# A change to a kernel

A Trainium2 kernel in raw Bass. Each change is traced through the code before it is run; then its result is given, and at the end why.

## The inputs

From the reference program:

~~~python
D_MODEL = 1024
BATCH = 1
SEQ = 512
DEPTH = 1
CHUNK = 64
MEM_LEN = 256
EPS = 1e-6
NEG = -1e30
FOX_HEAD_DIM = 64
D_FOX = 3 * D_MODEL // 4
FOX_HEADS = D_FOX // FOX_HEAD_DIM
Q_BLOCK = 128
D_S5 = 3 * D_MODEL // 4
S5_GROUP = 16
S5_GROUPS = D_S5 // S5_GROUP
S5_STATE = 64
D_MEM = D_MODEL // 2
MEM_HEADS = 4
MEM_HEAD_DIM = D_MEM // MEM_HEADS
N_BRANCH = 3
IN_SIZES = (D_FOX, D_FOX, D_FOX, FOX_HEADS, D_FOX,
            D_S5, D_S5,
            D_MEM, D_MEM,
            N_BRANCH * D_MODEL)
N_IN = sum(IN_SIZES)
DEPTH_2 = 2
HEAD_DIM = 64
A_Q_HEADS = 8
A_KV_HEADS = 2
B_GROUPS = ((128, 1), (512, 4), (2048, 16))
B_HEADS = 4
N_B = len(B_GROUPS)
D_FF = 4 * D_MODEL
GRID_W = 64
ROPE_THETA = 10000.0
A_Q_W = A_Q_HEADS * HEAD_DIM
A_KV_W = A_KV_HEADS * HEAD_DIM
B_W = B_HEADS * HEAD_DIM
IN_SIZES_2 = [A_Q_W, A_KV_W, A_KV_W] + [B_W] * (3 * N_B) + [D_MODEL, D_MODEL]
IN_W = sum(IN_SIZES_2)
IN_SPLITS = [int(v) for v in np.cumsum(IN_SIZES_2)[:-1]]
def setup_inputs(seed=0):
    out = dict(first_inputs(seed))
    for name, value in second_inputs(seed + 1).items():
        if name != "x":
            out[name + "_2"] = value
    return out
def setup_inputs(seed=0):
    import zlib
    import numpy as np
    out = dict(_drawn_inputs(seed))
    spreads = {}
    factors = {'g_norm': 8.0,
     'g_mem_norm': 8.0,
     'g_final': 2.84,
     'b_merge': 8.0,
     'lam_re': 64.0,
     'lam_im': 64.0,
     'log_step': 64.0,
     's5_b_re': 64.0,
     's5_b_im': 64.0,
     's5_c_re': 64.0,
     's5_c_im': 64.0,
     'b_glu': 8.0,
     'g_mix_2': 5.105,
     'q_norm_a_2': 8.0,
     'k_norm_a_2': 8.0,
     'q_norm_b_2': 8.0,
     'k_norm_b_2': 8.0}
    for name, (base, spread) in spreads.items():
        noise = np.random.default_rng([zlib.crc32(name.encode()), seed]).standard_normal(out[name].shape)
        drawn = base * np.exp(spread * noise) if base else spread * noise
        out[name] = __import__('jax').numpy.asarray(drawn.astype(out[name].dtype))
    for name, factor in factors.items():
        out[name] = (out[name] * factor).astype(out[name].dtype)
    return out
~~~

## The kernel

This version passes the check below. Parts that the changes do not touch are left out, as marked.

~~~python
import math
import numpy as np
import concourse.bass as bass
from concourse import mybir
F32 = mybir.dt.float32
F32R = mybir.dt.float32r
I32 = mybir.dt.int32
ALU = mybir.AluOpType
ACT = mybir.ActivationFunctionType
AX_X = mybir.AxisListType.X
P = 128
SEQ = 512
TT = SEQ // P
D = 1024
KD = D // P
EPS = 1e-6
NEG = -1e30
SLOTS = 3
# ... lines 19 to 21 left out
FOX_H, FOX_D, D_FOX = 12, 64, 768
# ... lines 23 to 26 left out
PARTS = G5 // G6
MEM, MEM_H, MEM_D = 256, 4, 128
O_Q, O_K, O_V, O_F, O_GF, O_U, O_GS, O_QM, O_GM, O_GL = (
# ... lines 30 to 44 left out
        self.sem = sem
# ... lines 46 to 48 left out
        self.K = K
# ... lines 50 to 72 left out
class Kit:
# ... lines 74 to 103 left out
    def slot(self, i):
# ... lines 105 to 139 left out
def load_weights(K, sp):
    for i, (src, _, _, _) in enumerate(K.slabs):
# ... lines 142 to 150 left out
        if len(src) == 1:
            sp.dma_start(K.slot(i), src[0]).then_inc(landed, 16)
        else:
            for s, part in enumerate(src):
                rows = slice(s * HD, (s + 1) * HD) if s < 2 else slice(0, P)
                blocks = slice(0, 4) if s < 2 else slice(4, 6)
                sp.dma_start(K.slot(i)[rows, blocks, :], part).then_inc(landed, 16)
def split_weights(K, pool):
    nc = K.nc
    hi_done, lo_done = K.sig("half_high"), K.sig("half_split")
    for j in range(len(K.half_at)):
# ... lines 162 to 166 left out
        raw = K.slot(i)[:, 2 * c:2 * c + 2, :] if i in K.deep else K.slot(i)[:, :, c * P:(c + 1) * P]
# ... lines 168 to 175 left out
def plan_slabs(K, T):
    halves = 0
    landed = [0] * SLOTS
    K.first = {}
    def add(name, w, rows, col0, cols, split=True, part=None, pairs=False, width=SLAB_W, below=None):
        nonlocal halves
        for c in range(0, cols, width):
            if part is not None and c // width != part:
                continue
            n = min(width, cols - c)
            cols_of = w[rows[0]:rows[1], col0 + c:col0 + c + n]
            if pairs:
                half = (rows[1] - rows[0]) // 2
                ap = [cols_of[s * half:(s + 1) * half].rearrange("(k d) n -> d k n", d=HD) for s in range(2)]
            else:
                ap = [cols_of.rearrange("(k p) n -> p k n", p=P)]
            deep = (rows[1] - rows[0]) // P
            if below is not None:
                ap.append(below[0][0:below[1], col0 + c:col0 + c + n].rearrange("(k p) n -> p k n", p=P))
                deep += below[1] // P
            slot = len(K.slabs) % SLOTS
            landed[slot] += len(ap)
            K.landings[len(K.slabs)] = landed[slot]
            K.first.setdefault(name, len(K.slabs))
            if split:
                K.half_of[len(K.slabs)] = halves
                K.position[(len(K.slabs), 0)], K.position[(len(K.slabs), 1)] = halves, halves + 1
                halves += 2
                if width == SEQ:
                    K.deep.add(len(K.slabs))
            K.slabs.append((ap, deep, n, split))
    K.ada_after = {}
    K.ada_order = []
    K.ada_slab = {}
# ... lines 210 to 215 left out
        last = len(K.slabs) - 1
        key = (last, 1) if K.slabs[last][3] else (last, None)
        K.ada_after[key] = len(K.slabs)
        K.ada_slab[len(K.slabs)] = (l, i)
        K.ada_order.append((l, i))
        K.done[len(K.slabs)] = (K.sig("ada_scaled").sem, l * 24 + i + 1)
        add(f"ada{l}{i}", T["w_ada_2"][l], (0, D), 0, 6 * D, False, part=i)
    w = T["w_in"][0]
    dm = (0, D)
# ... lines 225 to 233 stand in the diff
            ada(0)
    add("gf", w, dm, O_GF, 768)
    add("qm", w, dm, O_QM, 512)
    for i in range(2):
        add("mk", T["w_mem_kv"][0], dm, 0, 512, False, part=i)
        ada(0)
    for i in range(2):
        add("mv", T["w_mem_kv"][0], dm, 512, 512, False, part=i)
        if i < 1:
            ada(0)
    add("gm", w, dm, O_GM, 512)
    for mp in range(4):
        for b, (pw, rows) in enumerate((("w_proj_fox", 768), ("w_proj_s5", 768), ("w_proj_mem", 512))):
            add(f"merge{mp}{b}g", w, dm, O_GL + D * b, D, part=mp)
# ... lines 248 to 252 left out
    for i in range(4):
        add("out", T["w_out"][0], dm, 0, D, part=i)
        if i == 1:
            ada(0)
    for l in range(LAYERS):
# ... lines 258 to 261 left out
        for mp in range(4):
            add(f"m{l}{mp}ga", w2, dm, 3072, D, part=mp)
            add(f"m{l}{mp}gb", w2, dm, 4096, D, part=mp)
        for mp in range(4):
            add(f"m{l}{mp}p", T["w_branch_a_2"][l], (0, 512), 0, D, part=mp, pairs=True, below=(T["w_branch_b_2"][l], 256))
        for i in range(4):
            add(f"out{l}", T["w_out_2"][l], dm, 0, D, part=i)
            if l == 0 and i < 3:
                ada(0)
        for what, kg in FF_ORDER:
            for c in range(4):
                if what == 1:
                    add(f"ff1{l}{kg}{c}", T["w_ff1_2"][l], dm, 0, FF, part=4 * kg + c)
# ... lines 275 to 280 left out
    K.half_at = {h: key for key, h in K.position.items()}
    if n_ada != [24, 24] or K.ada_order != sorted(K.ada_order):
        raise ValueError(f"slabs of ada: {n_ada}")
def ada_scale(K, e, slab):
    l, i = K.ada_slab[slab]
    n = l * 24 + i
    w = K.slot(slab)
    K.slab_here(e, slab)
    for k in range(KD):
        ins = K.nc.scalar.activation(w[:, k, :], w[:, k, :], ACT.Copy, scale=K.c_act[:, k:k + 1])
    ins.then_inc(K.sig("ada_products").sem, 1)
def ada_add(K, e, slab):
# ... lines 293 to 297 left out
    K.nc.vector.tensor_reduce(K.ada_acc[:, n % 2, :], K.slot(slab).rearrange("p k n -> p n k"), AX_X, ALU.add
# ... lines 299 to 315 left out
def tiles_stage(K, tiles, banks, act=None, dve=None, act_on=None, after=None, entry=None, arriving=None, tensor_entry=None, act_lead=4,
                also=None, ahead=None, ada_bank=7, late=None, entry_at=None, waits=None, ada_lead=2, ada_lag=3):
    nc, ps = K.nc, K.ps
    made, taken, between = (K.sig(s) for s in ("tile_made", "tile_taken", "act_to_dve"))
    m0, t0, b0 = made.total, taken.total, between.total
    after = after or {}
# ... lines 322 to 346 left out
    with K.stage(entry, arriving[2] if arriving else tensor_entry) as block:
        @block.tensor
        def _(pe):
# ... lines 350 to 360 left out
            first = 0
            if arriving is not None:
                first = 2
# ... lines 364 to 372 left out
            for n, t in enumerate(tiles):
                if n < first:
# ... lines 375 to 434 left out
        K.close(scalar=between)
    n_ada = sum(len(x) for x in ada.values())
    K.sig("ada_taken").total += n_ada
    K.close(tensor=made, vector=taken)
    if n_ada:
        K.close(ada=K.sig("ada_taken"))
class Stream:
    def __init__(self, K, tiles, banks, take, arriving=None, also=None):
        self.K, self.tiles, self.banks, self.take_one = K, tiles, banks, take
# ... lines 444 to 455 left out
        K = self.K
# ... lines 457 to 476 left out
    def take(self, e, upto):
        while (self.took + 1) * self.size <= upto:
            n = self.took
            e.wait_ge(self.made.sem, self.m0 + n + 1)
            self.take_one(e, n, self.K.ps[:, self.banks[n], :]).then_inc(self.taken.sem, 1)
            self.took += 1
            if self.also is not None:
                self.also(e, n)
def products(bank, rows, cols, pairs, key):
    return [(bank, rows, cols, a, b, key, i == 0, i == len(pairs) - 1) for i, (a, b) in enumerate(pairs)]
def column_tiles(K, slab0, n_tiles, kt, rhs, n=SEQ, bank=0):
    out = []
    for m in range(n_tiles):
        s = slab0
        for _ in range(m // 2):
            s = K.next_slab(s)
        c = (m % 2) * P
        if K.slabs[s][3]:
            hi, lo = K.half(s, m % 2)
            rh, rl = rhs
            pairs = [p for k in range(kt) for p in ((hi[:, k, :], rh[:, k, 0:n]), (hi[:, k, :], rl[:, k, 0:n]),
                                                    (lo[:, k, :], rh[:, k, 0:n]))]
            out.append(products(bank, P, (0, n), pairs, (s, m % 2)))
        else:
            w = K.slot(s)
            out.append(products(bank, P, (0, n), [(w[:, k, c:c + P], rhs[:, k, 0:n]) for k in range(kt)], (s, None)))
    return out
# ... lines 504 to 513 left out
def add_square(K, e, x, n, sq):
    if n == 0:
        return K.nc.vector.tensor_tensor(K.sums, x, x, ALU.mult)
    ins = K.nc.vector.tensor_tensor(sq, x, x, ALU.mult)
# ... lines 518 to 520 left out
    return K.nc.vector.tensor_tensor(K.sums, K.sums, sq, ALU.add)
def norm_stage(K, src, gain, dst, shift, sums, last, twice=None, banks=(7, 6, 1)):
    nc, v, ps = K.nc, K.nc.vector, K.ps
    first, second, third = banks
# ... lines 525 to 534 left out
    tiles, outer = K.sig("tile_taken"), K.sig("outer_normed")
# ... lines 536 to 540 left out
    with K.stage(tensor_entry={}) as block:
        @block.tensor
        def _(pe):
# ... lines 544 to 581 left out
            spread_root(first, 4).then_inc(spread.sem, 1)
# ... lines 583 to 588 left out
        def _(e):
            e.wait_ge(turned.sem, t0 + 1)
            if twice is not None:
                nc.scalar.activation(nar[:, 3, :], ps[:, 2:6, 0], ACT.Sqrt, bias=K.eps_squared, scale=1.0 / D
                                     ).then_inc(root.sem, 1)
                e.wait_ge(turned.sem, t0 + 2)
                nc.scalar.activation(nar[:, 0, 2:4], ps[:, 6:8, 0], ACT.Sqrt, bias=K.eps[:, 0:1], scale=1.0 / D)
                nc.scalar.activation(nar[:, 0, 0:2], ps[:, 0:2, 0], ACT.Sqrt, bias=K.eps[:, 0:1], scale=1.0 / D
                                     ).then_inc(root.sem, 1)
            else:
                nc.scalar.activation(nar[:, 3, :], ps[:, 2:6, 0], ACT.Sqrt, bias=K.eps[:, 0:1], scale=1.0 / D
                                     ).then_inc(root.sem, 1)
            def round_up(k):
                e.wait_ge(scaled.sem, s0 + k + 1)
                nc.scalar.activation(dst[0][:, k, :], tmp[:, k % 2, :], ACT.Identity, bias=shift[:, k:k + 1]
                                     ).then_inc(high.sem, 1)
            for k in range(KD):
                round_up(k)
                if k == 1 and twice is not None:
                    e.wait_ge(spread.sem, w0 + 2)
                    nc.scalar.activation(outer_rstd[:, :], ps[:, second, :], ACT.Copy).then_inc(copied.sem, 1)
        @block.vector
        def _(e):
# ... lines 612 to 616 left out
            def low_part(k):
                e.wait_ge(high.sem, h0 + k + 1)
                v.scalar_tensor_tensor(dst[1][:, k, :], tmp[:, k % 2, :], shift[:, k:k + 1], dst[0][:, k, :].bitcast(F32),
                                       ALU.add, ALU.subtract).then_inc(low.sem, 1)
            e.wait_ge(spread.sem, w0 + 1)
            for k in range(KD):
                if k >= 2:
                    e.wait_ge(low.sem, l0 + k - 1)
                v.scalar_tensor_tensor(tmp[:, k % 2, :], src[:, k, :], gain[:, k:k + 1],
                                       ps[:, first, :], ALU.mult, ALU.mult).then_inc(scaled.sem, 1)
# ... lines 627 to 644 left out
    K.close(tensor=spread)
    before = dict(K.last)
    K.close(scalar=high, vector=low)
    if twice is not None:
        outer.total += 1
        K.close(vector=outer)
    return low, l0, before, 1
def attention_stage(K, steps, probs, turned, first_slab, stream=None, paces=None):
    nc, ps = K.nc, K.ps
# ... lines 654 to 705 left out
    with K.stage() as block:
# ... lines 707 to 769 left out
        def _(e):
            for i in range(U + LAG + 1):
                if stream is not None:
                    stream.take(e, paces[i])
# ... lines 774 to 784 left out
                if stream is not None:
                    stream.take(e, paces[i + 1] if GROUPS == 1 else (paces[i] + paces[i + 1]) // 2)
                j = i - LAG
                if 0 <= j < U:
# ... lines 789 to 791 left out
                    if GROUPS == 1:
                        e.wait_ge(T.sem, t0 + j + 1)
                        nc.scalar.activation(turned[j % T_BUFS][:, :, 0:w], t_pair(w), ACT.Copy).then_inc(C.sem, 1)
                    else:
                        flat = turned[j % T_BUFS].rearrange("p u n -> p (u n)")
                        for k in range(GROUPS):
                            g = GROUPS * j + k
                            e.wait_ge(T.sem, t0 + g + 1)
                            nc.scalar.activation(flat[:, 512 * k:512 * k + 512], ps[:, 4 + jobs[(j, k)] % 2, :], ACT.Copy
                                                 ).then_inc(C.sem, 1)
                if stream is not None and i == U + LAG:
                    stream.take(e, paces[-1])
        @block.vector
        def _(e):
            for i in range(U + LAG + 2):
# ... lines 807 to 814 left out
                if i < U:
# ... lines 816 to 823 left out
                    if st["bias"] is not None:
                        for u in range(2):
                            x = nc.vector.tensor_tensor_reduce(
                                out=s_view(i, u, w), in0=s_view(i, u, w), in1=st["bias"](u), scale=1.0, scalar=-3e38,
# ... lines 828 to 852 left out
    K.close(tensor=V, scalar=C, vector=N)
def wide_attention_stage(K, steps, probs, turned, stream, paces):
    nc, ps = K.nc, K.ps
# ... lines 856 to 863 left out
    with K.stage() as block:
# ... lines 865 to 904 left out
        def _(e):
            for i in range(U + 1):
                j = i - 1
                if j >= 0:
# ... lines 909 to 911 left out
                    for k in range(3):
                        e.wait_ge(T.sem, t0 + 3 * j + k + 1)
                        nc.scalar.activation(flat[:, 512 * k:512 * k + 512], ps[:, 4 + k % 2, :], ACT.Copy
# ... lines 915 to 922 left out
                stream.take(e, paces[i][0])
            stream.take(e, paces[U][2])
        @block.vector
        def _(e):
            for i in range(U + 1):
# ... lines 928 to 935 left out
                if i < U:
                    st = steps[i]
                    e.wait_ge(S.sem, s0 + i + 1)
                    for u in range(2):
                        x = nc.vector.tensor_tensor_reduce(
                            out=scores_of(u), in0=scores_of(u), in1=st["bias"](u), scale=1.0, scalar=-3e38,
# ... lines 942 to 954 left out
    K.close(tensor=V, scalar=C, vector=N)
# ... lines 956 to 982 left out
def s5_stages(K, T, arriving):
# ... lines 984 to 1025 left out
    staged = R("staged", [P, 4, SEQ], 89600)
    flog = K.xT[0:FOX_H, 6, :]
    qA = R("qA", [P, FOX_H // 2, SEQ], 0)
    kA = R("kA", [P, FOX_H // 2, SEQ], 12288)
    forget = R("forget", [P, 3, 2, SEQ], 24576)
    memn = R("memn", [P, 2, D], 36864)
    vS = R("vS", [P, TT, D_FOX], 49152)
# ... lines 1033 to 1038 left out
    K.fox = dict(qA=qA, kA=kA, vS=vS, forget=forget, causal=causal, memn=memn, here=here, load_forget=load_forget)
    bb1, bb2 = B1, B2
    ps = K.ps
    loaded, ready, turned, acted = (K.sig(s) for s in ("s5_loaded", "s5_ready", "s5_turned", "s5_acted"))
    spread = K.sig("log_step_spread")
    def load_parameters(sp):
        sp.wait_ge(K.sig("x_turned").sem, KD)
        sp.wait_ge(K.sig("x_squared").sem, TT)
        sp.dma_start(lamn[:, 0, 0:P5], T["lam_re"][0]).then_inc(loaded.sem, 16)
        sp.dma_start(lamn[:, 0, P5:P], T["lam_re"][0]).then_inc(loaded.sem, 16)
        sp.dma_start(lamn[:, 1, 0:P5], T["lam_im"][0]).then_inc(loaded.sem, 16)
        sp.dma_start(lamn[:, 1, P5:P], T["lam_im"][0]).then_inc(loaded.sem, 16)
        sp.dma_start(lscol[:, :], T["log_step"].rearrange("l g -> g l")).then_inc(loaded.sem, 16)
        sp.dma_start(B1[0:P5, :, :], T["s5_b_re"][0].rearrange("g p h -> p g h")).then_inc(loaded.sem, 16)
        sp.dma_start(B1[P5:P, :, :], T["s5_b_im"][0].rearrange("g p h -> p g h")).then_inc(loaded.sem, 16)
        sp.dma_start(crow[:, :, 0:P5], T["s5_c_re"][0].rearrange("(t g) h p -> (g h) t p", t=6)).then_inc(loaded.sem, 16)
# ... lines 1055 to 1073 stand in the diff
                                        ps.rearrange("p (c s) -> p s c", s=CH), ACT.Copy)
        if n < Q_N:
            if n == GS_N:
                e.wait_ge(xa.sem, 16)
            return nc.scalar.activation(K.gate[:, n - GS_N, :], ps, ACT.Copy)
# ... lines 1079 to 1088 stand in the diff
                e.wait_ge(away[x].sem, 16 * aways[x])
        rows = staged[:, slot:slot + 2, :].rearrange("p a n -> p (a n)")
        return nc.scalar.activation(rows[:, t * SLAB_W:(t + 1) * SLAB_W], ps[:, 0:SLAB_W], ACT.Copy)
    def also(e, n):
# ... lines 1093 to 1105 stand in the diff
                        staged[:, slot:slot + 2, :].rearrange("p a n -> p (a n)").rearrange("p (t n) -> p t n", t=TT)
                        ).then_inc(away[slot].sem, 16)
            aways[slot] += 1
    stream = Stream(K, tiles, [6 + n % 2 for n in range(len(tiles))], take, arriving, also)
    END = 24 * len(tiles)
# ... lines 1111 to 1118 stand in the diff
        "bk_turned", "toeplitz_made", "drive_made", "y_made"))
    (bkT_copied, pad_copied, sines, drive_swapped, scan_swapped, y_copied) = (K.sig(s) for s in (
        "bkT_copied", "toeplitz_copied", "sines_made", "drive_swapped", "scan_swapped", "y_copied"))
    laid, cosines = K.sig("toeplitz_laid"), K.sig("cosines_made")
    sm, ln, fr, qb, gelu = (K.sig(s) for s in ("forget_summed", "forget_ln", "forget_rows", "fox_loaded", "y_gelu"))
    u_back = [K.sig(f"u_back{n}") for n in range(2)]
    y_out = [K.sig(f"y_out{n}") for n in range(2)]
    y_back = [K.sig(f"y_back{n}") for n in range(2)]
    su_g = K.scratch_u.rearrange("(g h) (s c) -> h g s c", h=H5, s=CH)
    sy_g = K.scratch_y.rearrange("(g h) (s c) -> h g s c", h=H5, s=CH)
# ... lines 1129 to 1146 left out
    def next_turn(sp, n):
        sp.wait_ge(y_made.sem, n + 1)
        if n + 2 < PARTS:
            load_u(sp, n + 2)
        if n >= 1:
            load_y(sp, n - 1)
        store_y(sp, n)
    def spread_forget(sp):
        sp.wait_ge(sm.sem, 1)
        sp.dma_start(K.scratch_f, fw[:, 4, :]).then_inc(fr.sem, 16)
        sp.dma_start(causal[:, :], T["const_causal"]).then_inc(fr.sem, 16)
        sp.wait_ge(fr.sem, 32)
        for m in range(3):
# ... lines 1160 to 1166 stand in the diff
    K.sync_turns.setdefault(K.first["glu_z2"] + 1, []).append(spread_forget)
    before = dict(K.last)
    part = lambda n: slice(n * G6, (n + 1) * G6)
    shape2 = [P, G6, NC5]
    with K.stage(before, arriving[2]) as block:
        @block.tensor
        def _(pe):
            stream.feed(pe, 48)
            pe.wait_ge(loaded.sem, 16 * 9)
# ... lines 1176 to 1190 left out
            def turn_part(n):
                stream.feed(pe, turn_at[n])
# ... lines 1193 to 1198 left out
            def pad_part(n):
                stream.feed(pe, pad_at[n])
# ... lines 1201 to 1209 left out
            for n in range(PARTS):
# ... lines 1211 to 1218 left out
                if n + 1 < PARTS:
                    turn_part(n + 1)
                    pad_part(n + 1)
                stream.feed(pe, out_at[n])
# ... lines 1223 to 1229 left out
                    ins = nc.tensor.matmul(out, W[n % 2][:, g, 1:CH + 1, :], H[:, g, :], start=False, stop=True)
                ins.then_inc(y_made.sem, 1)
            stream.feed(pe, END)
        @block.scalar
        def _(e):
            e.dma_start(K.scratch_x.rearrange("(t p) n -> p t n", p=P), K.xT[:, :, :]).then_inc(xa.sem, 16)
            stream.take(e, 144)
            e.wait_ge(ready.sem, 3)
            nc.scalar.activation(tB[:, :, :], tE[:, :, :], ACT.Sin, scale=-TURN).then_inc(acted.sem, 1)
            nc.scalar.activation(tC[:, :, :], tE[:, :, :], ACT.Sin, scale=0.5 * TURN).then_inc(acted.sem, 1)
            stream.take(e, START - 24)
            def copy_turned(n):
                e.wait_ge(bk_turned.sem, n + 1)
                if n >= 1:
                    e.wait_ge(drive_made.sem, n)
                nc.scalar.activation(BkT[:, :, :], ps[:, 2:4, :].rearrange("p b n -> p (b n)").rearrange(
                    "p (g n) -> p g n", g=G6), ACT.Copy).then_inc(bkT_copied.sem, 1)
                stream.take(e, turn_at[n])
            def make_sines(n):
                e.wait_ge(angles.sem, n + 1)
                nc.scalar.activation(sinj[n % 2], cosj[n % 2][:, :, :], ACT.Sin, scale=TURN).then_inc(sines.sem, 1)
                nc.scalar.activation(half[:, :, :], cosj[n % 2][:, :, :], ACT.Sin, scale=0.5 * TURN
                                     ).then_inc(sines.sem, 1)
                e.wait_ge(sines.sem, 2 * n + 2)
                K.link(e, "act_step", nc.scalar.activation(half[:, :, :], half[:, :, :], ACT.Square, scale=2.0 ** 0.5))
                nc.scalar.activation(cosj[n % 2][:, :, :], half[:, :, :], ACT.Copy, bias=1.0, scale=-1.0
                                     ).then_inc(cosines.sem, 1)
            def lay_toeplitz(n):
                e.wait_ge(pad_made.sem, n + 1)
                if n >= 1:
                    e.wait_ge(laid.sem, 16 * CH * n)
                nc.scalar.activation(pad[:, :, 112:240], ps[0:H5, 0:2, :].rearrange("p b n -> p (b n)").rearrange(
                    "p (g n) -> p g n", g=G6), ACT.Copy).then_inc(pad_copied.sem, 1)
                stream.take(e, pad_at[n])
                e.wait_ge(pad_copied.sem, n + 1)
                if n >= 1:
# ... lines 1266 to 1273 stand in the diff
            copy_turned(0)
            make_sines(0)
            for n in range(PARTS):
                e.wait_ge(drive_made.sem, n + 1)
                if n >= 1:
                    e.wait_ge(state_made.sem, n)
                swapped(ps[:, 4, :].rearrange("p (g c) -> p g c", g=G6), drive_swapped)
                lay_toeplitz(n)
                if n + 1 < PARTS:
                    copy_turned(n + 1)
                    make_sines(n + 1)
                e.wait_ge(scan_made.sem, n + 1)
                swapped(Gs[:, :, :], scan_swapped)
                stream.take(e, pad_at[n + 1] if n + 1 < PARTS else out_at[n] - 24)
                e.wait_ge(y_made.sem, n + 1)
                if n >= 1:
                    e.wait_ge(y_out[(n - 1) % 2].sem, 16 * CH * ((n - 1) // 2 + 1))
                nc.scalar.activation(Y[:, :, :], ps[:, 5, :].rearrange("p (g c) -> p g c", g=G6), ACT.Copy
                                     ).then_inc(y_copied.sem, 1)
                stream.take(e, out_at[n])
# ... lines 1294 to 1303 stand in the diff
            step = lambda i: K.link(e, "act_step", i)
            step(nc.scalar.activation(fw[:, 2, :], flog, ACT.Abs))
            step(nc.scalar.activation(fw[:, 2, :], fw[:, 2, :], ACT.Exp, scale=-1.0))
            nc.scalar.activation(fw[:, 2, :], fw[:, 2, :], ACT.Ln, bias=K.one[0:FOX_H, 0:1]).then_inc(ln.sem, 1)
            stream.take(e, END - rest // 2)
            gelu_of(0)
            gelu_of(1)
            stream.take(e, END - rest // 4)
            gelu_of(2)
            gelu_of(3)
            stream.take(e, END)
            gelu_of(4)
# ... lines 1316 to 1322 stand in the diff
            e.wait_ge(loaded.sem, 16 * 9)
            v.tensor_scalar(lamn[:, 2, :], K.ones[0:G5, :], lscol[:, 0:1], None, ALU.mult).then_inc(spread.sem, 1)
            e.wait_ge(turned.sem, 1)
            step(v.tensor_copy(lam[:, :, :], K.ps[:, 0, 0:3 * G5].rearrange("p (i g) -> p i g", i=3)))
            e.wait_ge(turned.sem, 2)
            flat = C1[:, :, :].rearrange("p g h -> p (g h)")
            cps = K.ps[:, 1:3, :].rearrange("p b n -> p (b n)")
            v.tensor_copy(flat[0:P5], cps[0:P5, 0:G5 * H5])
            v.tensor_scalar(flat[P5:P], cps[P5:P, 0:G5 * H5], -1.0, None, ALU.mult).then_inc(ready.sem, 1)
            e.wait_ge(turned.sem, 3)
# ... lines 1333 to 1423 left out
            for n in range(PARTS):
                co, si = cosj[n % 2][:, :, :], sinj[n % 2]
                drive = ps[:, 4, :].rearrange("p (g c) -> p g c", g=G6)
                if n + 1 < PARTS:
                    drive_table(n + 1)
                if n + 1 < PARTS:
                    angle_table(n + 1)
                e.wait_ge(angles.sem, min(n + 2, PARTS))
# ... lines 1432 to 1438 left out
                if n + 1 < PARTS:
# ... lines 1440 to 1452 left out
            add_skip(PARTS - 2)
            e.wait_ge(y_made.sem, PARTS)
# ... lines 1455 to 1460 left out
            add_skip(PARTS - 1)
# ... lines 1462 to 1466 left out
    for g in (bk_made, w_made, angles, scan_made, state_made, d_done, bk_turned, pad_made, drive_made, y_made, bkT_copied,
              pad_copied, drive_swapped, scan_swapped, y_copied):
        g.total += PARTS
    sines.total += 2 * PARTS
    laid.total += 16 * CH * PARTS
    us.total += 16
    xa.total += 16
    for n in range(4):
        away[n].total += 16 * aways[n]
# ... lines 1476 to 1478 left out
    qb.total += 48
    K.sig("mem_loaded").total += 16
    gelu.total += 6
    K.close(vector=d_done, tensor=stream.made, scalar=gelu)
    arriving = (gelu, 0, {}, 1)
    tiles = []
    for i in range(3):
        tiles += column_tiles(K, K.first[f"glu_z{i}"], 2, 6, yP)
    th = [R("glu_tmp", [P, SEQ], 83968)[:, :], K.xT[:, 7, :]]
    gated = K.y_s5
    def glu_act(e, n, ps):
        nc.scalar.activation(gated[:, n, :], K.gate[:, n, :], ACT.Tanh, scale=0.5)
        return nc.scalar.activation(th[n % 2], ps[:, 0, :], ACT.Tanh, bias=K.half_b_glu[:, n:n + 1], scale=0.5)
# ... lines 1492 to 1498 left out
    tiles_stage(K, tiles, 1, act=glu_act, dve=glu_dve, arriving=arriving, act_lead=2, late=late, ada_lead=0)
# ... lines 1500 to 1502 left out
def load_stage(K, T):
    nc, R, ps = K.nc, K.region, K.ps
# ... lines 1505 to 1510 left out
    nar, dst = K.narrow, K.hT
# ... lines 1512 to 1522 left out
    K.g_norm, K.g_mem_norm, K.g_final = col("g_norm", 8), col("g_mem_norm", 8), col("g_final", 8)
    K.s5_d = col("s5_d", 6)
    K.g_mix = [col("g_mix_2", 8, 8 * l) for l in range(LAYERS)]
    K.g_mlp = [col("g_mlp_2", 8, 8 * l) for l in range(LAYERS)]
    K.c_col = col("c_2", 8)
    K.b_ada = [K.cols[:, 1, 48 * l:48 * l + 48] for l in range(LAYERS)]
# ... lines 1529 to 1532 left out
    with K.stage() as block:
# ... lines 1534 to 1564 left out
        def _(e):
# ... lines 1566 to 1574 left out
            nc.scalar.activation(nar[:, 3, :], nar[:, 0, :], ACT.Sqrt, bias=K.eps[:, 0:1], scale=1.0 / D
                                 ).then_inc(root.sem, 1)
            for n in range(4, KD):
                if n == 6:
                    e.wait_ge(rows_turned.sem, 1)
                    nc.scalar.activation(K.cols[:, 0, 0:n_rows], ps[:, 0, 0:n_rows], ACT.Copy)
                    nc.scalar.activation(K.cols[:, 1, 0:96], ps[:, 0, P:P + 96], ACT.Copy).then_inc(cols.sem, 1)
                e.wait_ge(turned.sem, n + 1)
                nc.scalar.activation(K.xT[:, n, :], ps[:, n, :], ACT.Copy).then_inc(by_act.sem, 1)
            for k in range(KD):
                e.wait_ge(scaled.sem, k + 1)
                nc.scalar.activation(dst[0][:, k, :], tmp[:, k % 2, :], ACT.Copy).then_inc(high.sem, 1)
        @block.vector
        def _(e):
# ... lines 1589 to 1604 left out
            def low_part(k):
                e.wait_ge(high.sem, k + 1)
                v.tensor_tensor(dst[1][:, k, :], tmp[:, k % 2, :], dst[0][:, k, :].bitcast(F32), ALU.subtract
# ... lines 1608 to 1628 left out
    K.close(loads=ld, tensor=spread, xdve=by_dve, xact=by_act, cols=cols)
    arriving = (low, 0, dict(K.last), 1)
    K.close(scalar=high, vector=low)
# ... lines 1632 to 1642 left out
    K.close(vector=ha, scalar=si)
    return arriving
def fox_stages(K, T, late):
    nc, R, ps = K.nc, K.region, K.ps
    v = nc.vector
    qA, kA, vS, forget, causal, memn, here = (K.fox[x] for x in ("qA", "kA", "vS", "forget", "causal", "memn", "here"))
    causal_half = R("causal_half", [P, P], 73728, mybir.dt.bfloat16)
    ident_half = R("ident_half", [P, P], 73984, mybir.dt.bfloat16)
    K.ident_half = ident_half[:, :]
    K.qm = [K.xT[:, 6, :], K.xT[:, 7, :]] + [R(f"qm{i}", [P, SEQ], 36864 + 2048 * i)[:, :] for i in range(2)]
    K.memT = R("memT", [P, KD, MEM], 40960)
    squares = R("mem_squares", [P, D], 45056)
    nar = K.narrow
    def take(e, n, x):
        if n < 6:
            return nc.scalar.activation(K.xT[:, n, :], x, ACT.Copy)
        return nc.scalar.activation(K.qm[n - 6], x, ACT.Copy, scale=MEM_D ** -0.5)
    tiles = column_tiles(K, K.first["gf"], 6, KD, K.hT) + column_tiles(K, K.first["qm"], 4, KD, K.hT)
    stream = Stream(K, tiles, [(6, 5, 7)[n % 3] for n in range(10)], take)
# ... lines 1662 to 1665 left out
    before = {name: x for name, x in K.last.items() if name != "ada"}
    with K.stage(before, {}) as block:
# ... lines 1668 to 1685 left out
        def _(e):
# ... lines 1687 to 1694 left out
            nc.scalar.activation(nar[:, 8, 0:2], nar[:, 7, 0:2], ACT.Sqrt, bias=K.eps[:, 0:1], scale=1.0 / D
                                 ).then_inc(root.sem, 1)
            stream.take(e, 24)
            e.wait_ge(inverted.sem, 1)
            for t in range(2):
                nc.scalar.activation(memn[:, t, :], memn[:, t, :], ACT.Copy, scale=nar[:, 9, t:t + 1]
                                     ).then_inc(scaled.sem, 1)
            stream.take(e, 72)
# ... lines 1703 to 1721 left out
    K.close(tensor=turned, scalar=scaled, vector=copied, store=stored, loads=K.sig("fox_loaded"))
# ... lines 1723 to 1725 left out
    for m in range(FOX_H // 2):
        for i in range(TT):
            w = (i + 1) * P
            def scores(u, c, n, m=m, i=i):
                rows = slice(u * FOX_D, (u + 1) * FOX_D)
                return qA[rows, m, i * P:(i + 1) * P], kA[rows, m, c:c + n]
# ... lines 1732 to 1738 left out
            def values(u, b, m=m):
                return vS[:, b, (2 * m + u) * FOX_D:(2 * m + u + 1) * FOX_D]
            steps.append(dict(width=w, chunks=[(c, min(256, w - c)) for c in range(0, w, 256)], scores=scores,
                              bias=bias, diagonal=causal_half[:, :], values=values,
                              place=lambda o, u: o[u * FOX_D:(u + 1) * FOX_D, 0:P], whole=lambda o: o[:, 0:P],
                              apart=True, ready=ready, behind=behind,
                              out=K.y_fox[:, m, i * P:(i + 1) * P]))
    attention_stage(K, steps, [probs[:, k] for k in range(3)], [turned[:, k] for k in range(2)], K.first["gf"], stream,
# ... lines 1747 to 1749 left out
    K.close(stream=stream.taken)
# ... lines 1751 to 1754 left out
def mem_stages(K, T):
# ... lines 1756 to 1766 left out
    tiles = column_tiles(K, K.first["mk"], 4, KD, memT, n=MEM)
    for i in range(2):
        s = K.first["mv"] + 2 * i
        w = K.slot(s)
# ... lines 1771 to 1775 left out
    def also(e, n):
        if n < 6:
            nc.scalar.activation(th[:, n, :], K.xT[:, n, :], ACT.Tanh, scale=0.5).then_inc(tanh.sem, 1)
# ... lines 1779 to 1787 left out
    tiles_stage(K, tiles, 1, dve=dve, also=also, ada_bank=6, late=last, ada_lag=5)
# ... lines 1789 to 1792 left out
    stream = Stream(K, column_tiles(K, K.first["gm"], 4, KD, K.hT), [(7, 6, 5)[n % 3] for n in range(4)],
                    lambda e, n, x: nc.scalar.activation(gm[:, n, :], x, ACT.Copy))
# ... lines 1795 to 1817 left out
    attention_stage(K, steps, [probs[:, k] for k in range(3)], [turned[:, k] for k in range(2)], K.first["gm"], stream,
                    [24 + 6 * i for i in range(9)] + [84, 96, 96])
    K.close(stream=stream.taken)
    before = dict(K.last)
    th = R("mem_tanh", [P, 4, SEQ], 32768)
    tanh, gated = K.sig("mem_tanh_made"), K.sig("mem_gated")
    with K.stage() as block:
        @block.scalar
        def _(e):
            for n in range(4):
                nc.scalar.activation(th[:, n, :], gm[:, n, :], ACT.Tanh, scale=0.5).then_inc(tanh.sem, 1)
# ... lines 1829 to 1835 left out
    K.close(vector=gated, scalar=tanh)
# ... lines 1837 to 1859 left out
    K.turn_before(K.position[(K.first["merge00g"], 0)], split_fox_and_s5)
    K.turn_before(K.position[(K.first["merge01g"], 0)], split_mem)
    branches = [(highs[a:b], lows[a:b], split.sem, b) for a, b in ((0, 6), (6, 12), (12, 16))]
    return before, branches
def merge_tiles(K, branches, n_pairs, names):
    tiles = []
    for mp in range(n_pairs):
        for b, (highs, lows, _, _) in enumerate(branches):
            g, p = names(mp, b)
            ga = column_tiles(K, g, 2, KD, K.hT)
# ... lines 1870 to 1875 left out
def merge_stage(K, branches, names, bias, merged, tmp, parts, tensor_entry):
# ... lines 1877 to 1882 left out
    def act(e, n, ps):
# ... lines 1884 to 1886 left out
        return nc.scalar.activation(tmp[:, n % 4, 0, :], ps[:, 0, :], ACT.Tanh, bias=bias[:, KD * b + m:KD * b + m + 1],
                                    scale=0.5)
# ... lines 1889 to 1902 left out
    tiles_stage(K, merge_tiles(K, branches, 4, names), 2, act=act, dve=dve, tensor_entry={}, entry_at=(2, tensor_entry),
                waits=waits)
# ... lines 1905 to 1911 left out
def block_one(K, T, arriving):
    nc, R = K.nc, K.region
    v = nc.vector
    K.y_s5 = R("y_s5", [P, 6, SEQ], 87552)
    K.y_fox = R("y_fox", [P, 6, SEQ], 75264)
    K.y_mem = R("y_mem", [P, 4, SEQ], 67072)
    late = s5_stages(K, T, arriving)
    fox_stages(K, T, late)
    before, branches = mem_stages(K, T)
# ... lines 1921 to 1924 left out
    merge_stage(K, branches,
                lambda mp, b: (K.first[f"merge{mp}{b}g"], K.first[f"merge{mp}{b}p"]), K.half_b_merge, merged, tmp, split, before)
    K.close(x_back=K.sig("x_back"))
# ... lines 1928 to 1944 left out
    def out_squares(e, n):
# ... lines 1946 to 1951 left out
        nc.scalar.activation(square[:, n % 2, 1, :], xq[:, n, :], ACT.Square, scale=K.g_both[:, n:n + 1]
# ... lines 1953 to 1957 left out
    tiles_stage(K, column_tiles(K, K.first["out"], KD, KD, split), 1, dve=out_dve, also=out_squares, ahead=first_gains,
# ... lines 1959 to 1961 left out
    K.outer = (xq, (squared, summed), sums, [[square[:, n % 2, x, :] for n in (KD - 2, KD - 1)] for x in range(2)])
QK = {0: 0, 1: 0, 2: 1, 3: 2, 4: 3, 6: 4, 7: 5, 9: 6, 10: 7}
def qkv_stage(K, l, rope, gn, arriving):
# ... lines 1965 to 1976 left out
    before = dict(K.last)
    def rotation(e, i):
# ... lines 1979 to 1983 left out
        for lo in range(0, HD, 2 * half):
            for x, y in ((lo, lo + half), (lo + half, lo)):
                gs = gn[:, i, y:y + half].unsqueeze(1).broadcast_to([P, TT, half])
                ins = v.scalar_tensor_tensor(TS[:, i, :, x:x + half], rope[:, a + 1, :, x:x + half], sc, gs,
# ... lines 1988 to 1990 left out
    first = K.first[f"qkv{l}"]
# ... lines 1992 to 1999 left out
    for x in range(24):
        K.weight_used((first + x // 2, x % 2), MA.sem, b["qkv_made"] + x + 1)
    with K.stage(before, arriving[2]) as block:
        @block.tensor
        def _(pe):
            for g in range(6):
# ... lines 2006 to 2010 left out
                for x in range(4):
                    slab, c = first + 2 * g + x // 2, x % 2
                    K.weight_here(pe, (slab, c))
                    hi, lo = K.half(slab, c)
                    for y in range(2):
# ... lines 2016 to 2018 left out
                        for t in range(TT):
                            out = K.ps[:, 4 - g % 2 * 4 + t, :]
                            xh, xl = (h[:, k, t * P:(t + 1) * P] for h in K.hT)
# ... lines 2022 to 2029 left out
        def _(e):
            for i in range(12):
# ... lines 2032 to 2035 left out
                if i in QK:
# ... lines 2037 to 2041 left out
                    nc.scalar.activation(small[:, q % 2, 1, 0:4 * heads(i)], small[:, q % 2, 0, 0:4 * heads(i)],
                                         ACT.Sqrt, bias=K.eps[:, 0:1], scale=1.0 / HD).then_inc(RO.sem, 1)
                if i not in QK:
                    nc.scalar.activation(bv[:, (i - 5) // 3], psv(i, n), ACT.Copy).then_inc(VT.sem, 1)
                elif i == 2:
                    nc.scalar.activation(av[:, :, :], psv(i, SLAB_W)[:, :, P:2 * P], ACT.Copy).then_inc(VT.sem, 1)
# ... lines 2048 to 2092 left out
    K.tok, K.pairs, K.av, K.bv = tok, pairs, av, bv
    K.close(tensor=MA, scalar=VT, vector=DO)
def turn_stage(K, turn, stream, paces):
    nc, ps = K.nc, K.ps
# ... lines 2097 to 2102 left out
    with K.stage(entry, tensor_entry={}) as block:
# ... lines 2104 to 2122 left out
        def _(e):
            e.wait_ge(K.sig("x_spilled").sem, K.sig("x_spilled").total)
            stream.take(e, paces[0])
            for n in range(len(turn)):
                if n < ACTED:
                    e.wait_ge(made.sem, m0 + n + 1)
                    nc.scalar.activation(turn[n][1], ps[:, n % BUFS, :], ACT.Copy).then_inc(acted.sem, 1)
                stream.take(e, paces[n + 1])
# ... lines 2131 to 2139 left out
    K.close(tensor=made, scalar=acted, vector=taken)
# ... lines 2141 to 2143 left out
    K.rope = rope, gn
# ... lines 2145 to 2163 left out
def layer(K, T, l):
# ... lines 2165 to 2170 left out
    K.close(gains=ga)
    if l == 0:
        xq, squared, sums, last = K.outer
        arriving = norm_stage(K, xq, gains[:, 3, :], K.hT, ada[:, 0:8], sums[1], last[1],
                              (squared, K.g_final, K.xT, sums[0], last[0]), banks=(2, 3, None))
    else:
        arriving = norm_stage(K, K.xT, gains[:, 0, :], K.hT, ada[:, 0:8], K.sums, K.square_last, banks=(0, 1, 6))
# ... lines 2178 to 2192 left out
    gate_slab = K.first[f"m{l}0ga"]
    tiles = []
    for mp in range(4):
        for b in "ab":
            tiles += column_tiles(K, K.first[f"m{l}{mp}g{b}"], 2, KD, K.hT)
    stream = Stream(K, tiles, [(6, 5, 7)[(n + 1) % 3] if n < 10 else 7 - n % 2 for n in range(16)],
                    lambda e, n, ps: nc.scalar.activation(gates[n], ps, ACT.Tanh, scale=0.5))
# ... lines 2200 to 2235 left out
    K.close(loads=ml)
# ... lines 2237 to 2255 left out
    K.turn_before(K.half_of[K.first[f"m{l}0p"]], split_ya)
    def high_part(k):
        nc.scalar.activation(highs[k], rows_of[k], ACT.Copy).then_inc(yh.sem, 1)
# ... lines 2259 to 2293 left out
    K.close(stream=stream.taken)
# ... lines 2295 to 2311 left out
    def mix_high(e, m):
        e.wait_ge(xs_made.sem, gated + m + 1)
        nc.scalar.activation(split[0][:, m, :], mixed[:, m % 2, 0, :], ACT.Copy).then_inc(xh.sem, 1)
        if m == 3:
            e.dma_start(K.xT[:, :, :], sx).then_inc(xb.sem, 16)
    tiles = []
    for m in range(KD):
        slab = K.first[f"m{l}{m // 2}p"]
# ... lines 2320 to 2322 left out
    before = dict(K.last)
    tiles_stage(K, tiles, 2, dve=mix_dve, also=mix_high, waits={(0, 0): (al.sem, al0 + 4), (0, 12): (yl.sem, yl0 + 2)})
# ... lines 2325 to 2331 left out
    K.close(x_back=xb, vector=xl, scalar=xh)
    def residual(m, ps, gate):
        return v.scalar_tensor_tensor(K.xT[:, m, :], ps[:, 0, :], gate[:, m:m + 1], K.xT[:, m, :], ALU.mult, ALU.add)
    K.sums = R(f"squares_summed{l}", [P, SEQ], 97664)[:, :]
    square = R(f"squared{l}", [P, 2, SEQ], 84992)
    K.square_last = square[:, 0, :]
# ... lines 2338 to 2346 left out
    tiles_stage(K, column_tiles(K, K.first[f"out{l}"], KD, KD, split), 1, dve=out_dve, ahead=mlp_gain,
                arriving=(xl, xl0, before, 5))
    ga.total += 1
    K.close(gains=ga)
    arriving = norm_stage(K, K.xT, gains[:, 1, :], K.hT, ada[:, 24:32], K.sums, K.square_last)
# ... lines 2352 to 2355 left out
    tiles, place, after, ended, made = [], [], {}, {}, 0
    for what, q in FF_ORDER:
        if what == 2:
            after[len(tiles)] = ended[q]
        for c in range(4):
            x = K.hT if what == 1 else [h[:, q % 2] for h in hid]
            tiles += column_tiles(K, K.first[f"ff{what}{l}{q}{c}"], 2, KD, x)
# ... lines 2363 to 2368 left out
    def ff_dve(e, n, ps):
# ... lines 2370 to 2376 left out
        sq, r = square[:, j % 2, :], rel[:, j % 4, :]
        hi, lo = (h[:, q % 2, m, :] for h in hid)
        K.link(e, "dve_step", v.tensor_tensor(sq, r, r, ALU.mult))
        K.link(e, "dve_step", v.tensor_copy(hi, sq))
        return v.tensor_tensor(lo, sq, hi.bitcast(F32), ALU.subtract)
# ... lines 2382 to 2384 left out
    tiles_stage(K, tiles, 1, act=ff_act, dve=ff_dve, act_on=lambda n: place[n][0] == 1, after=after, ahead=next_gains,
                arriving=arriving)
def turn_back_stage(K):
    v = K.nc.vector
    K.xo = K.region("xo", [P, TT, D], 0)
    tiles = []
# ... lines 2391 to 2394 left out
    tiles_stage(K, tiles, 1, dve=lambda e, n, ps: v.tensor_copy(K.xo[:, n // 2, (n % 2) * 512:(n % 2 + 1) * 512],
                                                                ps[:, 0, :]))
# ... lines 2397 to 2404 left out
def build(nc, T, out):
    K = Kit(nc)
    K.const = nc.alloc_sbuf_tensor("const", [P, 3 * P + 64], F32)
    K.ident, K.ones, K.swap = (K.const[:, i * P:(i + 1) * P] for i in range(3))
    K.counts = K.const[:, 3 * P:3 * P + 64]
    K.cols = nc.alloc_sbuf_tensor("cols", [P, 2, P], F32)
    K.eps = nc.alloc_sbuf_tensor("eps", [P, 1], F32)
    K.one = K.ones[:, 0:1]
    K.b_forget = nc.alloc_sbuf_tensor("b_forget_col", [FOX_H, 1], F32)
    K.half_b_glu = nc.alloc_sbuf_tensor("half_b_glu", [P, 6], F32)
    K.half_b_merge = nc.alloc_sbuf_tensor("half_b_merge", [P, 24], F32)
    K.c_act = nc.alloc_sbuf_tensor("c_act", [P, KD], F32)
    K.ada = nc.alloc_sbuf_tensor("ada", [P, LAYERS, 48], F32)
    K.ada_acc = nc.alloc_sbuf_tensor("ada_acc", [P, 2, SLAB_W], F32)
    K.gains = nc.alloc_sbuf_tensor("gains", [P, 4, KD], F32)
    K.narrow = nc.alloc_sbuf_tensor("narrow", [P, 14, TT], F32)
    K.g_both = K.narrow[:, 10:12, :].rearrange("p a b -> p (a b)")
    K.eps_squared = K.narrow[:, 12, 0:1]
    K.rowsum = nc.alloc_sbuf_tensor("rowsum", [P, 4, 2], F32)
    K.rowrec = nc.alloc_sbuf_tensor("rowrec", [P, 4, 2], F32)
    K.small = nc.alloc_sbuf_tensor("small", [P, 2, 4, 16], F32)
    K.negmax = nc.alloc_sbuf_tensor("negmax", [P, 4, 2], F32)
    K.rowmax = nc.alloc_sbuf_tensor("rowmax", [P, 4, 2], F32)
    x_at = nc.sbuf_base
    K.xT = nc.alloc_sbuf_tensor("xT", [P, KD, SEQ], F32)
# ... lines 2430 to 2432 left out
    K.x_high = nc.alloc_sbuf_tensor_at("x_high", [P, KD, SEQ], F32R, offset=x_at)
    K.hT = tuple(nc.alloc_sbuf_tensor(f"hT_{x}", [P, KD, SEQ], F32R) for x in ("high", "low"))
    K.ring = nc.alloc_sbuf_tensor("ring", [P, SLOTS, SLAB], F32)
    K.ring_hi, K.ring_lo = (nc.alloc_sbuf_tensor(f"ring_{x}", [P, 2, KD, SLAB_W], F32R) for x in ("high", "low"))
# ... lines 2437 to 2511 left out
~~~

## The check

Each version is built for the chip and then run in the instruction-level simulator with its race detector on. The run must end, and the outputs must be finite and agree with the reference within bounds. A version can fail by a data race, a semaphore race, a deadlock, NaN or inf, wrong values, a read of memory that it has not written, or a refusal by the build. The simulator fills memory that was never written with NaN and refuses most reads of bytes that still belong to an earlier tile.

## Change 1, to the kernel above

~~~diff
--- before.py
+++ after.py
@@ -225,9 +225,9 @@
     add("u", w, dm, O_U, 768)
     add("gs", w, dm, O_GS, 768)
     add("q", w, dm, O_Q, 768)
-    add("k", w, dm, O_K, 768)
     add("f", w, dm, O_F, SLAB_W)
     add("v", w, dm, O_V, 768)
+    add("k", w, dm, O_K, 768)
     for i in range(3):
         add(f"glu_z{i}", T["w_glu"][0], (0, 768), 0, 768, False, part=i)
         if i != 1:
@@ -1055,19 +1055,22 @@
         sp.dma_start(crow[:, :, P5:P], T["s5_c_im"][0].rearrange("(t g) h p -> (g h) t p", t=6)).then_inc(loaded.sem, 16)
     K.sync_turns[K.first["u"] + SLOTS] = [load_parameters]
     tiles = []
-    for name in ("u", "gs", "q", "k"):
+    for name in ("u", "gs", "q"):
         tiles += column_tiles(K, K.first[name], 6, KD, K.hT)
     tiles += [[m[:5] + ((K.first["f"], 2),) + m[6:] for m in t] for t in column_tiles(K, K.first["f"], 1, KD, K.hT)]
     for i in range(3):
         tiles += token_tiles(K, K.first["v"] + i, K.hT)
-    U_N, GS_N, Q_N, K_N, F_N, V_N = 0, 6, 12, 18, 24, 25
+    tiles += column_tiles(K, K.first["k"], 6, KD, K.hT)
+    U_N, GS_N, Q_N, F_N, V_N, K_N = 0, 6, 12, 18, 19, 31
     us, xa = K.sig("u_stored"), K.sig("x_away")
     away = [K.sig(f"qkv_away{n}") for n in range(4)]
     aways = [0] * 4
     su = K.scratch_u
     sq, sk, sv = K.scratch_q, K.scratch_k, K.scratch_v.rearrange("(t p) n -> p t n", p=P)
     def slot_of(n):
-        return (n - Q_N) % 4 if n < F_N else 2 * ((n - V_N) // TT % 2)
+        if V_N <= n < K_N:
+            return 2 * ((n - V_N) // TT % 2)
+        return (n - (Q_N if n < F_N else K_N)) % 4
     def take(e, n, ps):
         if n < GS_N:
             return nc.scalar.activation(uP[:, n, :].rearrange("p (s c) -> p s c", s=CH),
@@ -1079,10 +1082,11 @@
         if n == F_N:
             return nc.scalar.activation(flog, ps[0:FOX_H, :], ACT.Identity, bias=K.b_forget[:, 0:1])
         slot = slot_of(n)
-        if n < F_N:
-            if aways[slot]:
-                e.wait_ge(away[slot].sem, 16 * aways[slot])
-            return nc.scalar.activation(staged[:, slot, :], ps, ACT.Copy, scale=FOX_D ** -0.5 if n < K_N else 1.0)
+        if n < F_N or n >= K_N:
+            for x in (slot,) if n < F_N else (slot - slot % 2, slot):
+                if aways[x]:
+                    e.wait_ge(away[x].sem, 16 * aways[x])
+            return nc.scalar.activation(staged[:, slot, :], ps, ACT.Copy, scale=FOX_D ** -0.5 if n < F_N else 1.0)
         t = (n - V_N) % TT
         if t == 0:
             for x in (slot, slot + 1):
@@ -1093,13 +1097,13 @@
         if n == GS_N - 1:
             e.wait_ge(stream.taken.sem, stream.t0 + n + 1)
             e.dma_start(su.rearrange("(t p) n -> p t n", p=P), uP[:, :, :]).then_inc(us.sem, 16)
-        if Q_N <= n < F_N:
+        if Q_N <= n < F_N or n >= K_N:
             slot = slot_of(n)
-            dst, m = (sq, n - Q_N) if n < K_N else (sk, n - K_N)
+            dst, m = (sq, n - Q_N) if n < F_N else (sk, n - K_N)
             e.wait_ge(stream.taken.sem, stream.t0 + n + 1)
             e.dma_start(dst[m * P:(m + 1) * P, :], staged[:, slot, :]).then_inc(away[slot].sem, 16)
             aways[slot] += 1
-        if n >= V_N and (n - V_N) % TT == TT - 1:
+        if V_N <= n < K_N and (n - V_N) % TT == TT - 1:
             slot, i = slot_of(n), (n - V_N) // TT
             e.wait_ge(stream.taken.sem, stream.t0 + n + 1)
             e.dma_start(sv[:, :, i * SLAB_W:(i + 1) * SLAB_W],
@@ -1111,8 +1115,8 @@
     START, W_MADE = 264, 300
     turn_at = [(START if n == 0 else W_MADE + 66 * (n - 1) + 24) for n in range(PARTS)]
     pad_at = [(W_MADE if n == 0 else W_MADE + 66 * (n - 1) + 54) for n in range(PARTS)]
-    out_at = [W_MADE + 66 * (n + 1) for n in range(4)] + [660, 720]
-    turn_at[5], pad_at[5] = 588, 630
+    out_at = [366, 432, 535, 660, 767, 799]
+    turn_at[3:], pad_at[3:] = [456, 581, 706], [513, 638, 752]
     (bk_made, w_made, angles, scan_made, state_made, d_done) = (K.sig(s) for s in (
         "bk_made", "w_made", "angles_made", "scan_made", "state_made", "skip_added"))
     (bk_turned, pad_made, drive_made, y_made) = (K.sig(s) for s in (
@@ -1160,7 +1164,7 @@
             load_forget(sp, m)
     slab0 = K.first["u"]
     K.sync_turns[slab0 + 6] = [first_turn]
-    slab_at = lambda x: slab0 + (x // 48 if x < 600 else 13 + (x - 600) // 96)
+    slab_at = lambda x: slab0 + (x // 48 if x < 456 else 10 + (x - 456) // 96 if x < 744 else 13 + (x - 744) // 48)
     for n in range(PARTS):
         K.sync_turns.setdefault(min(slab_at(out_at[n]) + 3, K.first["glu_z0"]), []).append(lambda sp, n=n: next_turn(sp, n))
     K.sync_turns.setdefault(K.first["glu_z0"], []).append(lambda sp: load_y(sp, PARTS - 1))
@@ -1266,8 +1270,6 @@
                     e.wait_ge(y_made.sem, n)
                 for r in range(CH):
                     e.dma_start(TT5[r * H5:(r + 1) * H5, :, :], pad[:, :, r * H5:r * H5 + P]).then_inc(laid.sem, 16)
-                    if n == PARTS - 1 and r % 3 == 2:
-                        stream.take(e, out_at[n - 1] + 24 * (r // 3 + 1))
             def swapped(src, signal):
                 nc.scalar.activation(X[0:P5], src[P5:P], ACT.Copy)
                 nc.scalar.activation(X[P5:P], src[0:P5], ACT.Copy, scale=-1.0).then_inc(signal.sem, 1)
@@ -1294,10 +1296,10 @@
             def gelu_of(t):
                 e.wait_ge(d_done.sem, t + 1)
                 nc.scalar.activation(yP[:, t, :], yP[:, t, :], ACT.Gelu_apprx_tanh).then_inc(gelu.sem, 1)
-            for x in away:
-                e.wait_ge(x.sem, 16 * 3)
+            for x, n in zip(away, (4, 2, 2, 1)):
+                e.wait_ge(x.sem, 16 * n)
             e.dma_start(qA[:, :, :], sq.rearrange("(t p) n -> p t n", p=P)).then_inc(qb.sem, 16)
-            e.dma_start(kA[:, :, :], sk.rearrange("(t p) n -> p t n", p=P)).then_inc(qb.sem, 16)
+            e.dma_start(vS[:, :, :], sv).then_inc(qb.sem, 16)
             e.dma_start(memn[:, :, :], T["mem"][0].rearrange("(t p) d -> p t d", p=P)).then_inc(K.sig("mem_loaded").sem, 16)
             rest = END - out_at[-1]
             stream.take(e, END - rest * 3 // 4)
@@ -1316,7 +1318,7 @@
             gelu_of(5)
             for x in away:
                 e.wait_ge(x.sem, 16 * aways[away.index(x)])
-            e.dma_start(vS[:, :, :], sv).then_inc(qb.sem, 16)
+            e.dma_start(kA[:, :, :], sk.rearrange("(t p) n -> p t n", p=P)).then_inc(qb.sem, 16)
         @block.vector
         def _(e):
             step = lambda ins: K.link(e, "dve_step", ins)
~~~

### Trace

1. Hunks in order.
 - Slabs: "k" moves behind "f" and "v". The order becomes u, gs, q, f, v, k.
 - Tile list and indices: `U_N, GS_N, Q_N, F_N, V_N, K_N = 0, 6, 12, 18, 19, 31`, 37 tiles.
 - `slot_of`, `take`, `also`: q and k use single slots of `staged`, v uses pairs; semaphores `away[0..3]`.
 - Pace tables `out_at`, `turn_at[3:]`, `pad_at[3:]` are replaced.
 - `slab_at` is replaced.
 - The `stream.take` calls inside the last `lay_toeplitz` are removed.
 - Waits become (4, 2, 2, 1). `vS` is loaded early and `kA` late, on semaphore `qb`.

2. Slab numbers. u, gs and q are 18 tiles, or 432 products, on 9 slabs. f is 432 to 455 on slab 9, and 432 // 48 = 9. v is 456 to 743, 96 per slab, on slabs 10 to 12. k starts at 744 on slab 13. `slab_at` agrees with the order of `add`, and END = 24 * 37 = 888.

3. Staging slots. q (12 to 17) takes slots 0, 1, 2, 3, 0, 1. The v groups take slots 0, 2, 0. k (31 to 36) takes 0, 1, 2, 3, 0, 1. Store counts after q are 2, 2, 1, 1; after v they are 4, 2, 2, 1; after k they are 6, 4, 3, 2. Is a pair overwritten while its v store is in flight, given that only the even slot's semaphore counts it? Tile 32 (slot 1) waits on `(slot - slot % 2, slot)`, so on `away[0]` at 80 and `away[1]` at 32. Tile 34 (slot 3) waits on `away[2]` at 48. That tuple covers the odd halves.

4. Waits (4, 2, 2, 1). ACT reaches them after `stream.take(e, out_at[5])` with 799, so 33 tiles, k tiles 31 and 32 included. Could k's stores fill the count early? Tile 31 already waited for `away[0]` at 64 before its store was issued, and tile 32 for `away[1]` at 32. No k store is yet on slots 2 and 3. The Trainium skill warns that two DMAs in flight on one semaphore can fill each other's count; here each slot's next store follows a full wait on the last.

5. The early `vS` load. It writes region bytes 49152 to 61440 before `d_done` reaches 6, where the old load came after `gelu_of(5)`. The places of `uP` and `Y` are in left-out lines, so an overlap cannot be decided here.

6. Pace order on the PE: turn0 264, pad0 300; turn1 324, pad1 354, out0 366; turn2 390, pad2 420, out1 432; turn3 456, pad3 513, out2 535; turn4 581, pad4 638, out3 660; turn5 706, pad5 752, out4 767; out5 799. The numbers never decrease.

7. Do PE feeding and ACT taking still fit together? The stream has two banks, `[6 + n % 2 ...]`, so tile j can start only when tile j - 2 has been taken, meaning j - 1 tiles taken. ACT takes whole tiles only: `while (self.took + 1) * self.size <= upto`, with size 24. `feed` is left out, but paces such as 324, 390 and `24 + 6 * i` elsewhere count single products, so `feed(pe, X)` starts tile (X - 1) // 24.

8. ACT waits for a turn in `copy_turned(n + 1)`: `e.wait_ge(bk_turned.sem, n + 1)` stands before its own `stream.take(e, turn_at[n])`. On the PE, `turn_part` opens with `stream.feed(pe, turn_at[n])`, so that increment follows the feed. The tiles already taken then come from `out_at[n - 1]` and from `pad_at[n]` in `lay_toeplitz(n)`.
 - turn1: feed 324 starts tile 13 and needs 12 taken; pad0 = 300 gives 12. It fits exactly.
 - turn2: feed 390 starts tile 16 and needs 15; out0 = 366 gives 15.
 - turn3: feed 456 ends in tile 18 and needs 17; out1 = 432 gives 18.
 - turn4: feed 581 covers products 576 to 580 of tile 24 and needs 23; out2 = 535 gives 22, since 22 * 24 = 528 and 23 * 24 = 552. `pad_at[3]` = 513 adds none.

9. Follow turn4. In its trip n = 3, ACT passes `lay_toeplitz(3)`, takes nothing new, issues the `laid` DMAs, and enters `copy_turned(4)`, waiting for `bk_turned` at 5. The PE stands inside `feed(pe, 581)`: tile 24 writes bank 6, still holding tile 22, which only ACT takes. Tile 22 is taken at the earliest in the `stream.take(e, turn_at[4])` after that wait. The PE waits for ACT and ACT waits for the PE.

10. Does anything else free tile 22? `stream.take` appears only in this ACT program. The removed calls served only `n == PARTS - 1`, so they would not have acted at n = 3. Were the old numbers sound by the same count? Old turn4 = 522 needed 20 taken and out2 = 498 gave 20; old turn5 = 588 needed 23 and out3 = 564 gave 23. The model accepts the passing code, with exact fits, and rejects the new table.

11. The other new paces. turn5: feed 706 starts tile 29 and needs 28, while out3 = 660 gives 27: the same cycle again, were it reached. The `y_made` waits: out2 = 535 needs 21 and pad3 = 513 gives 21; out3 = 660 needs 26 and pad4 = 638 gives 26; out4 = 767 needs 30 and pad5 = 752 gives 31; out5 = 799 needs 32 and the take at 775 gives 32. Those close.

12. Weighing. Slots, store counts and slab numbers hold. The overlap of the early `vS` load is open but comes later in the program. The cycle at turn4 does not depend on timing: it follows from 535 against 581 with two banks, and is met in part 3 of the S5 stage. One unseen support is that `feed` starts a partial tile, which the uneven paces indicate. The forecast is that PE and ACT will wait on each other for ever.

Verdict before the run: it deadlocks (chance of passing: 14 in 100).

### Result

The version deadlocked.

~~~text
DeadlockException: Deadlock detected!
simulate(): machine quiescent with 20 timeline(s) still parked — deadlock:
  Core 0: PE waits for ACT, ACT waits for PE.
  Core 0: PE is stuck at I-1124 (Matmult, kernel.py:473): stream_taken (Sem138) is 22 and must b
~~~

## Trying a fix

Step 9 found this fault. PE's Matmult waits on `stream_taken`, which is 22; the required value is cut off, but by step 8 it is 23 for `feed(pe, 581)`. The ACT half is cut too. With ACT's takes and the two banks as they are, `turn_at[4] = 581` must drop to at most 576, and step 11's twin, 706, to at most 696.

~~~diff
--- before.py
+++ after.py
@@ -1117,5 +1117,5 @@
     pad_at = [(W_MADE if n == 0 else W_MADE + 66 * (n - 1) + 54) for n in range(PARTS)]
     out_at = [366, 432, 535, 660, 767, 799]
-    turn_at[3:], pad_at[3:] = [456, 581, 706], [513, 638, 752]
+    turn_at[3:], pad_at[3:] = [456, 570, 690], [513, 638, 752]
     (bk_made, w_made, angles, scan_made, state_made, d_done) = (K.sig(s) for s in (
         "bk_made", "w_made", "angles_made", "scan_made", "state_made", "skip_added"))
~~~

Pace 570 stays in tile 23 and needs 22 taken, which 535 gives; pace 690 stays in tile 28 and needs 27, which 660 gives. Later pad feeds are drained by ACT's own takes after `scan_made`, as at 513, which the run passed. Output paces and slab turns are unchanged. The main risk is what the deadlock hid: the early `vS` load may overlap a live region placed in left-out lines. A pass is somewhat more likely than not. Chance of passing: 66 in 100.

The patched version passed the check.

The run confirms that paces 570 and 690 let parts 4 and 5 turn and the stream end in the simulator (not run on a chip). The patch cures the wait cycle and adds no wait. It gives up 11 products fed ahead of part 4's turn and 16 ahead of part 5's. The second number was never tested alone. No other pace needs mending by the same count.

## Why change 1 failed

With two banks, the tile in which a feed ends needs all but one of the tiles before it taken. Where the producer's signal follows that feed and the consumer takes more only after the signal, the earlier takes must already supply that count. The rule comes from the code's own semaphores and bank reuse. The old tables kept to it, with exact fits at part 4 and part 5. A chip would be harmed too: the Trainium skill lists an unsatisfiable set of semaphore waits as a cause of kernel hangs (not run on a chip).

The trace in hindsight. The forecast of a deadlock was right. Steps 8 and 9 decided it and hold. Step 7 rested on the left-out body of `feed`; a PE stuck at a count of 22 supports its reading that a partial tile is started. Step 11's second cycle at turn5 was never reached, so not run; the patched version lowers that pace as well. Step 5's doubt about the early `vS` load is settled for the simulator only: that load stays in the patched version, which passed.

To carry over. When pace numbers of a stream shared by two engines are changed, count at each cross-engine wait the whole tiles the consumer has already taken, and compare them, where the tiles use the banks in even rotation, with the number, counted from zero, of the last tile the producer must start before it signals, less the number of banks, plus one.
